# A change to a kernel

A Trainium2 kernel in Tile. Each change is traced through the code before it is run; then its result is given, and at the end why.

## The inputs

From the reference program:

~~~python
D_MODEL = 2048
BATCH = 1
SEQ = 256
DEPTH = 1
CTX_LEN = 256
GRID_W = 64
D_CONV = D_MODEL // 2
CONV_WIDTH = 31
CONV_PAD = (CONV_WIDTH - 1) // 2
D_HGRN = D_MODEL // 2
HGRN_HEAD_DIM = 128
HGRN_HEADS = D_HGRN // HGRN_HEAD_DIM
HGRN_CHUNK = 64
D_FF = 4 * D_MODEL
N_MOD = 6
EPS = 1e-6
D_IN = 5 * D_HGRN + 2 * D_CONV + 2 * D_MODEL
kernel_name = 'hybrid_conformer_hgrn2_diffusion_block'
_drawn_inputs = setup_inputs
def setup_inputs(seed: int = 0) -> dict:
    key = jax.random.key(seed)
    ks = jax.random.split(key, 24)
    f32 = jnp.float32
    def nrm(k, shape, scale):
        return jax.random.normal(k, shape, f32) * scale
    def gain(k, shape):
        return 1.0 + 0.05 * jax.random.normal(k, shape, f32)
    return {
        'x': nrm(ks[0], (BATCH, SEQ, D_MODEL), 1.0),
        'c': nrm(ks[1], (BATCH, D_MODEL), 1.0),
        'ctx': nrm(ks[2], (BATCH, CTX_LEN, D_MODEL), 1.0),
        'c_ctx': nrm(ks[3], (D_MODEL,), 1.0),
        'w_mod': nrm(ks[4], (DEPTH, D_MODEL, N_MOD * D_MODEL), 0.5 * D_MODEL ** -0.5),
        'b_mod': nrm(ks[5], (DEPTH, N_MOD * D_MODEL), 0.02),
        'norm_pre_mix': gain(ks[6], (DEPTH, D_MODEL)),
        'norm_post_mix': gain(ks[7], (DEPTH, D_MODEL)),
        'norm_pre_mlp': gain(ks[8], (DEPTH, D_MODEL)),
        'norm_post_mlp': gain(ks[9], (DEPTH, D_MODEL)),
        'w_in': nrm(ks[10], (DEPTH, D_MODEL, D_IN), D_MODEL ** -0.5),
        'conv_dw_w': nrm(ks[11], (DEPTH, CONV_WIDTH, D_CONV), CONV_WIDTH ** -0.5),
        'conv_dw_b': nrm(ks[12], (DEPTH, D_CONV), 0.02),
        'conv_ln_g': gain(ks[13], (DEPTH, D_CONV)),
        'conv_ln_b': nrm(ks[14], (DEPTH, D_CONV), 0.02),
        'conv_pw_w': nrm(ks[15], (DEPTH, D_CONV, D_MODEL), D_CONV ** -0.5),
        'hgrn_lb_logits': nrm(ks[16], (2, DEPTH + 1, D_HGRN), 0.5),
        'hgrn_norm_g': gain(ks[17], (DEPTH, D_HGRN)),
        'hgrn_out_w': nrm(ks[18], (DEPTH, D_HGRN, D_MODEL), D_HGRN ** -0.5),
        'w_out': nrm(ks[19], (DEPTH, D_MODEL, D_MODEL), D_MODEL ** -0.5),
        'mlp_w1': nrm(ks[20], (DEPTH, D_MODEL, D_FF), D_MODEL ** -0.5),
        'mlp_w2': nrm(ks[21], (DEPTH, D_FF, D_MODEL), D_FF ** -0.5),
    }
def setup_inputs(seed=0):
    import zlib
    import numpy as np
    out = dict(_drawn_inputs(seed))
    spreads = {}
    factors = {'ctx': 5.557,
     'c_ctx': 6.981,
     'norm_pre_mix': 3.022,
     'norm_post_mix': 3.584,
     'norm_pre_mlp': 3.554,
     'norm_post_mlp': 3.82,
     'conv_dw_b': 20.792,
     'conv_ln_g': 23.655,
     'conv_ln_b': 61.48,
     'hgrn_lb_logits': 6.371,
     'hgrn_norm_g': 5.442}
    for name, (base, spread) in spreads.items():
        noise = np.random.default_rng([zlib.crc32(name.encode()), seed]).standard_normal(out[name].shape)
        drawn = base * np.exp(spread * noise) if base else spread * noise
        out[name] = __import__('jax').numpy.asarray(drawn.astype(out[name].dtype))
    for name, factor in factors.items():
        out[name] = (out[name] * factor).astype(out[name].dtype)
    return out
~~~

## The kernel

This version passes the check below. Parts that the changes do not touch are left out, as marked.

~~~python
import collections
from contextlib import ExitStack
import numpy as np
import concourse.bass as bass
import concourse.tile as tile
from concourse import mybir
F32 = mybir.dt.float32
F32R = mybir.dt.float32r
I32 = mybir.dt.int32
U8 = mybir.dt.uint8
AF = mybir.ActivationFunctionType
ALU = mybir.AluOpType
P = 128
T = 256
D = 2048
KT = D // P
DH = 1024
NH = 8
CW = 31
PAD = 15
GW = 64
ROWS = T // GW
EPS = 1e-6
TW = 1024
PAGE = 1024
NPAGE = 29
AHEAD = 4
LAST = 3
FIRST = 3
END = 6
WARM = 28
PB = 4
LIVE = 3
RAWS = 5
KP = 12
WHOLE = 2
FETCH = 13
_PACK = [("c", 16), ("cc", 16), ("bmod", 96), ("g_pm", 16), ("g_pl", 16),
         ("dww", 8 * CW), ("dwb", 8), ("lng", 8), ("lnb", 8), ("lbl", 32), ("hng", 8), ("ident", 128)]
_OFF = {}
# ... lines 41 to 44 left out
NPACK = _o
LEVELS = (1, 2, 4, 8, 16, 32)
class Stream:
    def __init__(self, kn):
        self.kn = kn
        self.items = []
        self.done = 0
        self.behind = []
        self.ready = collections.deque()
        self.raws = collections.deque()
        self.dma = None
    def add(self, ap, paged=False):
        self.items.append((ap, None, paged))
    def add_whole(self, ap, paged=False):
        self.items.append((ap, "whole", paged))
    def add_gemv(self, ap, fn):
        self.items.append((ap, fn, False))
    def fetch(self):
        ap, fn, paged = self.items[self.done + len(self.raws)]
        kn = self.kn
        if fn == "whole" and paged:
            raw = kn.page(F32, "rawpage")[:, :TW]
        else:
            raw = kn.wp.tile([P, TW], F32, name="raw", tag="raw", bufs=RAWS)
        with ExitStack() as after:
            if kn.queued is not None and self.dma is not None:
                after.enter_context(kn.tc.issue_after(self.dma.ins))
            self.dma = kn.nc.sync.dma_start(raw, ap)
        self.raws.append(raw)
    def fetch_to(self, n):
        while len(self.raws) < n:
            out = [fn == "whole" and paged for _, fn, paged in self.items[self.done:self.done + len(self.raws) + 1]]
            if out.count(False) > RAWS or out.count(True) > FETCH - RAWS:
                return
            self.fetch()
    def whole(self):
        self.fetch_to(1)
        self.done += 1
        return self.raws.popleft()
    def prepare(self, behind=()):
# ... lines 85 to 87 left out
        raw = self.raws.popleft()
        kn = self.kn
        nc = kn.nc
        if fn is not None:
            with kn.tc.issue_after(kn.los[-1].ins):
                fn(raw)
# ... lines 94 to 96 left out
        else:
            hi = kn.wp.tile([P, TW], F32R, name="whi", tag="whi", bufs=AHEAD)
            lo = kn.wp.tile([P, TW], F32R, name="wlo", tag="wlo", bufs=AHEAD)
        with ExitStack() as after:
            for ins in self.behind[0] if self.behind else ():
                after.enter_context(kn.tc.issue_after(ins.ins))
            self.behind = self.behind[1:]
            kn.his.append(nc.scalar.activation(out=hi, in_=raw, func=AF.Copy))
            for ins in behind:
                after.enter_context(kn.tc.issue_after(ins.ins))
            kn.los.append(nc.vector.tensor_tensor(lo, raw, hi.bitcast(F32), op=ALU.subtract))
        self.ready.append((hi, lo))
    def next(self, ahead=AHEAD):
        while len(self.ready) < ahead and self.done < len(self.items):
            self.prepare()
        while ahead > 1 and self.done < len(self.items) and self.items[self.done][1] is not None:
            self.prepare()
        return self.ready.popleft()
class Kernel:
    def __init__(self, ctx, tc, a, out):
# ... lines 117 to 120 left out
        self.wp = ctx.enter_context(tc.tile_pool(name="wp", bufs=1))
        self.pg = ctx.enter_context(tc.tile_pool(name="pg", bufs=1))
        self.sp = ctx.enter_context(tc.tile_pool(name="sp", bufs=1))
        self.cp = ctx.enter_context(tc.tile_pool(name="cp", bufs=1))
        self.dr = ctx.enter_context(tc.tile_pool(name="dr", bufs=1, space=bass.MemoryType.DRAM))
        self.ps = ctx.enter_context(tc.tile_pool(name="ps", bufs=1, space=bass.MemoryType.PSUM))
# ... lines 127 to 129 left out
        self.queued = None
        self.room = True
    def push(self, gen):
        self.bg.append(gen)
        return gen
    def pump(self, us):
        self.credit = max(self.credit, min(self.credit + us, 2.5))
        for gen in list(self.bg)[:LIVE]:
            while self.credit > 0:
                try:
                    with self.tc.issue_after(self.los[-2].ins):
                        cost = next(gen)
                except StopIteration:
                    self.bg.remove(gen)
                    break
                if cost is None:
                    break
                self.credit -= cost
    def finish(self, gen):
        while gen in self.bg:
            self.credit = 100.0
            self.pump(0.0)
        self.credit = 0.0
    def pe(self, fn, *args, **kw):
        with ExitStack() as after:
            if self.queued:
                after.enter_context(self.tc.issue_after(self.queued[-1]))
            ins = fn(*args, **kw)
        if self.queued is not None:
            self.queued.append(ins.ins)
        return ins
    def page(self, dt, name):
        return self.pg.tile([P, PAGE], dt, name=name, tag="page", bufs=NPAGE)
    def bank(self):
        return self.ps.tile([P, 512], F32, name="bank", tag="bank", bufs=8)
    def small(self, n, name):
        if n <= T:
            return self.sp.tile([P, T], F32, name=name, tag="t1", bufs=7)[:, :n]
        if n <= 512:
            return self.sp.tile([P, 512], F32, name=name, tag="t2", bufs=5)[:, :n]
        return self.page(F32, name)[:, :n]
    def at(self, pages, b, n=1):
        return pages[b // PB][:, (b % PB) * T:(b % PB + n) * T]
    def pages(self, n, dt, name):
        return [self.page(dt, f"{name}{j}") for j in range(n)]
    def parts(self, n, name):
        pages = [self.page(F32R, f"{name}{j}") for j in range(n // 2)]
        return [pages[b // 2][:, (b % 2) * 512:(b % 2 + 1) * 512] for b in range(n)]
    def operand(self, parts):
        return lambda k: (parts[k][:, :T], parts[k][:, T:], parts[k])
    def split_parts(self, src, parts, b, n):
        for j in range(n):
            self.split(src[:, j * T:(j + 1) * T], parts[b + j][:, :T], parts[b + j][:, T:])
    def total(self, acc, out):
        t = self.small(T, "terms")
        self.nc.scalar.copy(out=t, in_=acc[:, T:])
        self.nc.vector.tensor_tensor(out, acc[:, :T], t, op=ALU.add)
    def totals(self, accs, out):
        for j, acc in enumerate(accs):
            self.total(acc, out[:, j * T:(j + 1) * T])
        return out
    def split(self, src, hi, lo):
        return self.nc.scalar.activation(out=hi, in_=src, func=AF.Copy), self.nc.vector.tensor_tensor(lo, src, hi.bitcast(F32), op=ALU.subtract)
    def mm3(self, out, w, x, first, last):
        mm = self.nc.tensor.matmul
        self.pe(mm, out, w[0], x[0], start=first, stop=False)
        self.pe(mm, out, w[0], x[1], start=False, stop=False)
        self.pe(mm, out, w[1], x[0], start=False, stop=last)
    def mm2(self, bank, w, x, ks, nk):
        nc = self.nc
        cut = lambda i: slice(i * P, (i + 1) * P)
        for i, k in enumerate(ks):
            nc.tensor.matmul(bank, w[0][:, cut(i)], x(k)[2], start=(k == 0), stop=False)
        for i, k in enumerate(ks):
            nc.tensor.matmul(bank[:, T:], w[1][:, cut(i)], x(k)[0], start=False, stop=(k == nk - 1))
    def mm3r(self, out, x, w, first, last):
        mm = self.nc.tensor.matmul
        self.pe(mm, out, x[0], w[0], start=first, stop=False)
        self.pe(mm, out, x[0], w[1], start=False, stop=False)
        self.pe(mm, out, x[1], w[0], start=False, stop=last)
    def blocks(self, n, x, nk, evac, us, group=2, first=0):
        for b0 in range(first, first + n, group):
            accs = []
            for j in range(group):
                accs.append(self.bank())
                for h in range(nk // 8):
                    hi, lo = self.stream.next()
                    self.mm2(accs[j], (hi, lo), x, range(8 * h, 8 * h + 8), nk)
                    if h < nk // 8 - 1 or j < group - 1:
                        self.pump(us)
            evac(b0, accs)
            self.pump(us)
    def tokens(self, x, evac, us, end=False, nk=KT, groups=2, pairs=False, pre=None, halves=False, begin=None, turnwise=False, keep=False):
        order = [(tb, j) for j in range(2) for tb in range(2)] if pairs else [(tb, j) for tb in range(2) for j in range(2)]
        def banks(g):
            accs = [self.bank() for _ in range(4)]
            def part(w, k, tb, j):
                xh, xl = x(k)[:2]
                t, c = slice(tb * P, (tb + 1) * P), slice(j * 512, (j + 1) * 512)
                self.mm3r(accs[2 * tb + j], (xh[:, t], xl[:, t]), (w[0][:, c], w[1][:, c]), k == 0, k == (nk - END if end and g == groups - 1 and halves and (tb, j) == order[-1] else nk) - 1)
            return accs, part
        ahead = nk // 2 if turnwise else 0
        begun = []
        for g in range(groups if ahead else 0):
            self.room = not keep
            begun.append(banks(g))
            for k in range(ahead):
                if pre is not None:
                    pre(g, k)
                w = self.stream.next(AHEAD)
# ... lines 240 to 242 left out
        for g in range(groups):
            last = end and g == groups - 1
            n = nk - (END if last else LAST)
            self.room = not keep
            accs, part = begun[g] if ahead else banks(g)
            for k in range(ahead, n):
                self.room = not keep or not ahead and 4 <= k < 7
                if pre is not None:
                    pre(g, k)
                w = self.stream.next(AHEAD)
# ... lines 253 to 255 left out
            ws = [self.stream.next(min(AHEAD, nk - k) if last else AHEAD) for k in range(n, nk)]
            if last and begin is not None:
                next(begin)
                for tb, j in order[:3]:
# ... lines 260 to 274 left out
            for tb, j in order:
                if last and halves and (tb, j) == order[-1]:
                    accs[-1] = [accs[-1]]
                    for h in range(2):
                        accs[-1].append(self.bank()[:, :T])
                        c = slice(j * 512 + h * T, j * 512 + (h + 1) * T)
                        for k, w in enumerate(ws):
                            xh, xl = x(n + k)[:2]
                            t = slice(tb * P, (tb + 1) * P)
                            self.mm3r(accs[-1][-1], (xh[:, t], xl[:, t]), (w[0][:, c], w[1][:, c]), k == 0, k == len(ws) - 1)
                    continue
                for k, w in enumerate(ws):
                    part(w, n + k, tb, j)
# ... lines 288 to 290 left out
    def cut(self, pages, tb, c):
        return pages[2 * tb + c // 2][:, (c % 2) * 512:(c % 2 + 1) * 512]
    def squares(self, out, src):
        junk = self.small(src.shape[-1], "junk")
        self.nc.scalar.activation(out=junk, in_=src, func=AF.Square, accum_out=out)
    def squares2(self, out, src):
        junk = self.small(512, "junk")
        h = src.shape[-1] // 2
        self.nc.scalar.activation(out=junk[:, :h], in_=src[:, :h], func=AF.Square, accum_out=out[:, 0:1])
        s = src[:, h:]
        self.nc.vector.scalar_tensor_tensor(junk[:, h:], s, 1.0, s, op0=ALU.mult, op1=ALU.mult, accum_out=out[:, 1:2])
    def rstd_tok(self, parts):
        r = self.cp.tile([P, 1], F32, name="rtok", tag="rtok", bufs=4)
        self.summed = self.nc.vector.tensor_reduce(r, parts, axis=mybir.AxisListType.X, op=ALU.add)
        return r, *self.rstd(r, r, 1.0 / D)
    def rstd(self, ms, out, scale):
        nc = self.nc
        sqrt = nc.scalar.activation(out=out, in_=ms, func=AF.Sqrt, scale=scale, bias=self.eps)
        return sqrt, nc.vector.reciprocal(out=out, in_=out)
    def run(self):
        nc, a = self.nc, self.a
        pack = self.cp.tile([P, NPACK], F32, name="pack")
# ... lines 313 to 315 left out
        self.ones = self.cp.tile([P, P], F32, name="ones")
        nc.vector.memset(self.ones, 1.0)
        self.ones_r = self.cp.tile([P, P], F32R, name="ones_r")
        nc.scalar.copy(out=self.ones_r, in_=self.ones)
        self.grow, self.grow_gen = {}, {}
        self.mean = self.cp.tile([P, P], F32, name="mean")
        nc.vector.memset(self.mean, 1.0 / DH)
        self.eps = self.cp.tile([P, 1], F32, name="eps")
        nc.vector.memset(self.eps, EPS)
        self.vp = []
        self.modv = self.cp.tile([P, 2 * KT], F32, name="modv")
        self.dot = self.cp.tile([P, 64], F32, name="dot")
# ... lines 328 to 331 left out
        sc = self.cp.tile([P, 32], F32, name="silu_c")
# ... lines 333 to 337 left out
        self.lb = self.cp.tile([P, 16], F32, name="lb")
        self.lbm = self.cp.tile([P, 16], F32, name="lbm")
        mx = self.cp.tile([P, 16], F32, name="lb_mx")
        e2 = self.cp.tile([P, 32], F32, name="lb_e")
# ... lines 342 to 352 left out
        for k in range(KT):
            if k < WHOLE:
                for t in range(KT // 4):
                    st.add_whole(a["wms"][KT // 4 * k + t], paged=True)
            else:
                st.add_whole(a["wmd"][k - WHOLE])
                if k % 4 == 0:
                    st.add(a["wf0"][k // 4])
                for t in range(KP // 4):
                    st.add_whole(a["wm0"][KP // 4 * (k - WHOLE) + t], paged=True)
            if k % 2 == 0:
                st.add(a["wi0"][k // 2])
# ... lines 365 to 369 left out
        for j in range(2):
            for b in range(32):
                gq.append((a["wmt"][j * 32 + b], lambda raw, j=j, b=b: self.dots(raw, j, b)))
        for i in range(2):
            for h in range(2):
                for k in range(KT):
                    gq.append((a["wm1"][(i * KT + k) * 2 + h], lambda raw, i=i, k=k, h=h: self.gemv(raw, i, k, h)))
        def gemv(n):
            for _ in range(n):
                if gq:
                    st.add_gemv(*gq.popleft())
        def w_in(b):
            for h in range(2):
                st.add(a["wi1"][2 * b + h])
# ... lines 384 to 408 left out
        def w1(q):
            for b in range(32):
                st.add(a["w1"][q * 32 + b], paged=q == 0 and 0 < b < FIRST)
                if b % 6 == 5:
                    gemv(1)
        def w2(q):
            for b in range(32):
                st.add(a["w2"][q * 32 + (b // 8 % 2 * 2 + b // 16) * 8 + b % 8], paged=q == 3 and 32 - END <= b < 32 - LAST)
                if b % 6 == 5:
                    gemv(1)
        for q in range(4):
            w1(q)
            w2(q)
        assert not gq
        bc = lambda r, n: r.rearrange("p (o t) -> p o t", o=1).broadcast_to([P, n, T])
        xt = [self.pages(4, F32, "x") for i in range(2)]
        xT = self.pages(8, F32, "xT")
        hp, hparts = [], [[], []]
        r4 = self.cp.tile([P, 4], F32, name="r4")
        first = self.cp.tile([P, 1], F32, name="first")
        ssq0 = self.cp.tile([P, 8], F32, name="ssq0")
# ... lines 430 to 435 left out
        for i in range(2):
            ps = self.bank()
            for n, k in enumerate(range(KP, KT)):
                self.pe(nc.tensor.transpose, out=ps[:, n * P:(n + 1) * P], in_=sc[:, i * KT + k:i * KT + k + 1].broadcast_to([P, P]), identity=v["ident"])
            nc.scalar.copy(out=srow[:, i * 512:(i + 1) * 512], in_=ps)
        st.fetch_to(FETCH)
        def block(k):
            return xT[k // 2][:, k % 2 * 512:(k % 2 + 1) * 512]
        def turn_inputs():
            junk = [self.page(F32, "junk")[:, :TW] for i in range(2)]
            square = [None, None]
            for h in range(2):
                for i in range(2):
# ... lines 449 to 454 left out
                    for k in range(8 * h, 8 * h + 8, 2):
# ... lines 456 to 465 left out
                        else:
                            with self.tc.issue_after(square[1].ins):
                                self.last = nc.scalar.copy(out=o, in_=pv)
            nc.vector.tensor_reduce(r4, ssq0.rearrange("p (t n) -> p t n", n=2), axis=mybir.AxisListType.X, op=ALU.add)
            self.rstd(r4, r4, 1.0 / D)
# ... lines 471 to 477 left out
        def normed(k, *behind):
            x = block(k)
            with ExitStack() as after:
                for ins in behind:
                    after.enter_context(self.tc.issue_after(ins.ins))
                self.last3 = nc.vector.tensor_tensor(x, x, rrow, op=ALU.mult)
        def hx(i):
            return self.operand(hparts[i])
        A = self.cp.tile([P, 2 * KT], F32, name="A")
        Av = A.rearrange("p (i k) -> p i k", i=2)
        B = self.cp.tile([P, 2 * KT], F32, name="B")
# ... lines 489 to 491 left out
        def both(k):
            pg = hp[k].rearrange("p (i s t) -> p s i t", i=2, s=2)
            return pg[:, 0], pg[:, 1]
        fq = collections.deque()
        bias1 = self.cp.tile([P, KT], F32, name="bias1")
# ... lines 497 to 510 left out
        def gates(accs):
            e = self.page(F32, "fg")
            for d, acc in enumerate(accs):
                o = e[:, 2 * d * T:2 * (d + 1) * T]
                if d:
                    o = bass.AP(o.tensor, o.offset + T, [o.ap[0], [-T, 2], [1, T]])
                    acc = acc.rearrange("p (i t) -> p i t", i=2)
                nc.scalar.activation(out=o, in_=acc, func=AF.Sigmoid)
            return e
# ... lines 520 to 559 left out
        def sums(k, *behind):
            if k < WHOLE:
                return None
            part = self.cp.tile([P, 4], F32, name="part", tag="part", bufs=2)
# ... lines 564 to 575 left out
        def parts(q, *behind, lo=()):
            st.behind = [behind]
            st.prepare(lo)
            q.append(st.ready.popleft())
# ... lines 580 to 630 left out
        masks = self.cp.tile([P, 6 * 64], U8, name="masks")
# ... lines 632 to 641 left out
        def ev_q(b, accs):
            acc = self.totals(accs, self.small(512, "sum"))
            sg = self.small(512, "sg")
            nc.scalar.activation(out=sg, in_=acc, func=AF.Sigmoid)
            nc.vector.scalar_tensor_tensor(self.at(self.qp, b, 2), acc, P ** -0.5, sg, op0=ALU.mult, op1=ALU.mult)
        self.blocks(8, hlat, KT, ev_q, 1.2)
        self.on = []
        self.osq = self.cp.tile([P, 2 * NH], F32, name="osq")
        self.ended = 0
# ... lines 651 to 669 left out
        def ev_cg(b, accs):
            acc = self.totals(accs, self.at(cgp, b, 2))
            nc.scalar.activation(out=acc, in_=acc, func=AF.Sigmoid)
# ... lines 673 to 675 left out
        RW = GW + 2 * PAD
# ... lines 677 to 681 left out
        def ev_cv(b, accs):
            acc = self.totals(accs, self.small(512, "sum"))
            sg = self.at(cgp, b, 2)
            if b < 4:
                for j in range(2):
                    nc.vector.tensor_tensor(uhv[b + j][:, :, PAD:PAD + GW], acc[:, j * T:(j + 1) * T].rearrange("p (r w) -> p r w", r=ROWS),
                                            sg[:, j * T:(j + 1) * T].rearrange("p (r w) -> p r w", r=ROWS), op=ALU.mult)
            else:
                nc.vector.tensor_tensor(uvv[:, b - 4:b - 2, :], acc.rearrange("p (b t) -> p b t", b=2), sg.rearrange("p (b t) -> p b t", b=2), op=ALU.mult)
# ... lines 691 to 694 left out
        def ev_g(tb, c, acc):
            s = self.sg[tb][:, c * 512:(c + 1) * 512]
            nc.scalar.activation(out=s, in_=acc, func=AF.Sigmoid)
            nc.vector.tensor_tensor(s, acc, s, op=ALU.mult)
# ... lines 699 to 702 left out
        def ev_gate(i):
            def ev(tb, c, acc):
                if c % 2 == 0:
                    gp[i][2 * tb + c // 2] = self.page(F32, "gate")
                nc.scalar.activation(out=self.cut(gp[i], tb, c), in_=acc, func=AF.Sigmoid)
            return ev
# ... lines 709 to 712 left out
        def ev_ho(tb, c, acc):
            y = self.cut(gp[1], tb, c)
            nc.vector.tensor_tensor(y, acc, y, op=ALU.mult)
# ... lines 716 to 718 left out
        def ev_pw(tb, c, acc):
            z, y = self.cut(gp[0], tb, c), self.cut(gp[1], tb, c)
            nc.vector.tensor_tensor(z, acc, z, op=ALU.mult)
            nc.vector.tensor_tensor(z, z, y, op=ALU.add)
        def turn_z():
            for k in range(0, KT, 2):
                ps = self.bank()
                for j in range(2):
                    o = (k + j) % 8 * P
                    for tb in range(2):
                        nc.tensor.transpose(out=ps[:, j * T + tb * P:j * T + (tb + 1) * P], in_=gp[0][2 * tb + k // 8][:, o:o + P], identity=v["ident"])
                self.split(ps, self.at(zh, k, 2), self.at(zl, k, 2))
                yield
        zturn = turn_z()
        def pre_pw(g, k):
            for _ in range(2 * (g == 1 and k > 2)):
                next(zturn)
        def pre_wo(g, k):
            if g == 0 and 2 < k < 7:
                next(zturn)
            if g == 0 and 7 < k < 12:
                j = k - 8
                with self.tc.issue_after(self.los[-1].ins):
                    nc.gpsimd.dma_start(xr[j][:, :TW], a["x"][(j // 2) * P:(j // 2 + 1) * P, (j % 2) * TW:(j % 2 + 1) * TW])
# ... lines 743 to 746 left out
        ssq = self.cp.tile([P, 9], F32, name="ssq")
        def gain_row(i, c):
            self.finish(self.grow_gen[i, c // 2])
            return self.grow[i, c // 2][:, (c % 2) * 512:(c % 2 + 1) * 512]
        ssq2 = self.cp.tile([P, 4], F32, name="ssq2")
        sx, sxy, syy = (self.cp.tile([P, n], F32, name=f"s{n}{m}") for m, n in enumerate((4, 4, 5)))
        A2 = self.cp.tile([P, KT], F32, name="A2")
        def gained(tb, c, acc):
            nc.vector.tensor_tensor(self.cut(yp, tb, c), acc, gain_row(0, c), op=ALU.mult)
        less, more = (self.cp.tile([P, 1], F32, name=f"sxx{n}") for n in range(2))
        def square(out, src):
            nc.vector.scalar_tensor_tensor(self.small(src.shape[-1], "junk"), src, 1.0, src, op0=ALU.mult, op1=ALU.mult, accum_out=out)
# ... lines 759 to 795 left out
        def dot(x, y, c):
            return nc.vector.scalar_tensor_tensor(self.small(512, "junk"), y, 2.0, x, op0=ALU.mult, op1=ALU.mult, accum_out=sxy[:, c:c + 1])
        def scale(tb, i, r, s=slice(0, 512)):
            return nc.vector.tensor_scalar(out=self.cut(yp, tb, i)[:, s], in0=self.cut(xr, tb, i)[:, s], scalar1=r, scalar2=None, op0=ALU.mult)
        def total(parts):
            out = self.cp.tile([P, 1], F32, name="total", tag="total", bufs=4)
            return out, nc.vector.tensor_reduce(out, parts, axis=mybir.AxisListType.X, op=ALU.add)
        def ev_last(x, y, q, acc):
# ... lines 804 to 814 left out
            t, u = (self.cp.tile([P, 1], F32, name=f"u{n}") for n in range(2))
# ... lines 816 to 818 left out
            r2 = self.cp.tile([P, 1], F32, name="r2")
# ... lines 820 to 824 left out
            self.diags = d2, d12
            def add(i, s, scaled=True):
                x1 = self.cut(xr, 1, i)[:, s]
                nc.vector.scalar_tensor_tensor(x1, self.cut(yp, 1, i)[:, s], r, x1, op0=ALU.mult, op1=ALU.add)
                return scaled and scale(1, i, r2, s)
# ... lines 830 to 842 left out
            def ev(tb, c, acc):
                if c % 2 == 0:
                    self.hidden[tb] = self.page(F32, "turned")
                r = self.small(512, "relu")
                nc.scalar.activation(out=r, in_=acc, func=AF.Relu)
                sq = self.small(512, "rsq")
                nc.scalar.activation(out=sq, in_=r, func=AF.Square)
                self.turn_blocks(self.hidden[tb], c % 2, sq)
                if (tb, c % 2) == (1, 1):
                    turns.setdefault(q, []).append(self.push(self.turn_hidden(hid, q, list(self.hidden))))
# ... lines 853 to 855 left out
        def gained2(yp, tb, c, s=slice(0, 512)):
            nc.vector.tensor_tensor(self.cut(yp, tb, c)[:, s], self.cut(y2, tb, c)[:, s], gain_row(1, c)[:, s], op=ALU.mult)
        def down(q):
            uh_, ul_ = hid[q]
            def pre(g, k):
                if (g, k) == (1, 6):
                    self.finish(turns[q][1])
            def ev(tb, c, acc):
# ... lines 864 to 869 left out
                if q < 3:
                    return
                if not end:
                    self.squares(ssq[:, 4 * tb + c:4 * tb + c + 1], y)
                    gained2(yp, tb, c)
# ... lines 875 to 889 left out
                for i in range(4):
                    x1, o = self.cut(xr, tb, i), self.out[tb * P:(tb + 1) * P, i * 512:(i + 1) * 512]
                    if end and i == 0:
                        halves = [(self.bank()[:, :T], slice(h * T, (h + 1) * T)) for h in range(2)]
                        for ps, s in halves:
                            nc.tensor.matmul(ps, v["ident"], x1[:, s], start=True, stop=False)
                        self.warm(10)
                        diag = self.small(P, "diag")
                        nc.scalar.activation(out=diag, in_=v["ident"], func=AF.Copy, scale=r)
                        for ps, s in halves:
                            nc.tensor.matmul(ps, diag, self.cut(yp, tb, i)[:, s], start=False, stop=True)
                        for ps, s in halves:
                            nc.scalar.copy(out=x1[:, s], in_=ps)
                            nc.scalar.dma_start(o[:, s], x1[:, s])
                        continue
                    for s in (slice(0, T), slice(T, 512)) if end and i in (1, 3) else (slice(0, 512),):
                        nc.vector.scalar_tensor_tensor(x1[:, s], self.cut(yp, tb, i)[:, s], r, x1[:, s], op0=ALU.mult, op1=ALU.add)
                        nc.sync.dma_start(o[:, s], x1[:, s])
            yp = self.pages(4, F32, "gained") if q == 3 else None
            self.tokens(lambda k: (self.at(uh_, k), self.at(ul_, k)), ev, 1.4, end=q == 3, halves=q == 3, pre=pre, turnwise=True, keep=True)
        for q in range(4):
            up(q)
            down(q)
    def first_up(self, y, x, A, B, h2):
# ... lines 914 to 918 left out
        def load(k, *behind, lo=()):
            st.behind = [behind] if behind else []
            st.prepare(lo)
            ws[k] = st.ready.popleft()
        def put(o, k, tb):
            return self.pe(nc.tensor.transpose, out=o, in_=y[2 * tb + k // 8][:, k % 8 * P:(k % 8 + 1) * P], identity=ident)
        def high(k, tb, ps):
            a, b = cols(k)
            return nc.scalar.activation(out=h2[k][:, toks[tb]], in_=ps, func=AF.Identity, scale=a, bias=b)
        def low(k, tb, t):
            return nc.vector.tensor_tensor(h2[k][:, T:][:, toks[tb]], t, h2[k][:, toks[tb]].bitcast(F32), op=ALU.subtract)
        def full(ps, k):
            a, b = cols(k)
            t = self.small(ps.shape[-1], "turned")
            return t, nc.scalar.activation(out=t, in_=ps, func=AF.Identity, scale=a, bias=b)
        def mm(k, tb, j, term):
            x_, w_ = ((0, 0), (0, 1), (1, 0))[term]
            self.pe(nc.tensor.matmul, accs[tb][j], h2[k][:, x_ * T:(x_ + 1) * T][:, toks[tb]], ws[k][w_][:, j * 512:(j + 1) * 512],
                    start=(k == 0 and term == 0), stop=(k == KT - 1 and term == 2))
        def row(k, tb, terms=(0, 1, 2)):
            for j in range(2):
                for term in terms:
                    mm(k, tb, j, term)
# ... lines 942 to 1007 left out
        for k in range(FIRST, KT):
# ... lines 1009 to 1018 left out
            if k == FIRST:
                load(k + 1, last, lo=[done])
            elif k < KT - 1:
                ws[k + 1] = st.next(min(AHEAD, 1 + (k - FIRST) // 2))
            for tb in range(2):
# ... lines 1024 to 1040 left out
    def split_at(self, src, parts, t):
        return self.split(src, parts[:, t], parts[:, T:][:, t])
    def turn_blocks(self, page, j, src):
        out = page[:, :TW].rearrange("p (j b r) -> p b j r", j=4, b=8)[:, 4 * j:4 * j + 4]
        self.nc.vector.transpose(out=out, in_=src.rearrange("p (b j r) -> p b j r", b=4, j=4))
    def turn_hidden(self, hid, q, pages):
# ... lines 1047 to 1049 left out
        for tb in range(2):
            back.append(self.swapped(pages[tb]))
        for _ in range(10):
            yield None
# ... lines 1054 to 1063 left out
    def warm(self, n=WARM):
        ps = self.bank()
        for _ in range(n):
            self.pe(self.nc.tensor.matmul, ps[:, :P], self.ones_r, self.ones_r, start=True, stop=True)
    def swapped(self, page):
        nc = self.nc
        there = self.dr.tile([P, TW], F32, name="there", tag="there", bufs=4)
        nc.gpsimd.dma_start(there, page[:, :TW])
        back = self.page(F32, "back")[:, :TW]
        for j in range(4):
            nc.gpsimd.dma_start(back[32 * j:32 * j + 32].rearrange("c (i f) -> c i f", i=4),
                                there[:, j * T:(j + 1) * T].rearrange("(i c) f -> c i f", i=4))
        return back
# ... lines 1077 to 1090 left out
    def dots(self, raw, j, b):
        nc = self.nc
        if b == 0:
            self.srow = self.silu_row()
        if (j, b) == (0, 20):
            self.load_row(1)
        nc.vector.scalar_tensor_tensor(raw, raw, 1.0, self.srow, op0=ALU.mult, op1=ALU.mult, accum_out=self.dot[:, 32 * j + b:32 * j + b + 1])
        if (j, b) == (1, 31):
            o = 3 * KT
            nc.vector.tensor_tensor(self.dot[:, 0:32], self.dot[:, 0:32], self.dot[:, 32:64], op=ALU.add)
            nc.vector.tensor_tensor(self.modv, self.dot[:, 0:32], self.v["bmod"][:, o:o + 32], op=ALU.add)
    def load_row(self, j):
        self.crow = self.page(F32, "silu_row")[:, :TW]
        with self.tc.issue_after(self.stream.dma.ins):
            self.nc.sync.dma_start(self.crow, self.a["crow"][j:j + 1, :].partition_broadcast(P))
    def silu_row(self):
        nc = self.nc
        row = self.crow
        for i in range(2):
            s = row[:, i * 512:(i + 1) * 512]
            t = self.small(512, "sig")
            nc.scalar.activation(out=t, in_=s, func=AF.Sigmoid)
            nc.vector.tensor_tensor(s, s, t, op=ALU.mult)
        return row
    def gain_row(self, acc, i, h):
# ... lines 1116 to 1119 left out
        yield None
        while not self.room:
            yield None
        nc.vector.tensor_tensor(acc[0:1, :], acc[0:1, :], b, op=ALU.add)
        parts = []
        for j in range(2):
            parts.append([self.sp.tile([P, 512], F32R, name="gpart", tag="t2", bufs=5) for i in range(2)])
# ... lines 1127 to 1139 left out
    def values(self, ch, hx, tiles, begun=None):
        nc = self.nc
        accs = [self.bank() for _ in range(4)]
        for kq in range(begun is not None, 8):
            hi, lo = tiles()
            for k2 in range(2):
                k = 2 * kq + k2
                s = slice(k2 * 512, (k2 + 1) * 512)
                cuts = [(accs[2 * i + tb], slice(tb * P, (tb + 1) * P), *hx(i)(k)[:2]) for i in range(2) for tb in range(2)]
                first, last = k == 2 * (begun is not None), k == KT - 1
                def small_terms(o, t, xl):
                    self.pe(nc.tensor.matmul, o, xl[:, t], hi[:, s], start=False, stop=last)
# ... lines 1152 to 1160 left out
            if kq == 7:
                self.vp.append(begun or self.pages(2, F32, f"v{ch}"))
                for i in range(2):
                    for tb in range(2):
# ... lines 1165 to 1167 left out
                        else:
                            nc.scalar.copy(out=v, in_=acc)
            yield
    def values_begun(self, hx, w):
        nc = self.nc
        pages = self.pages(2, F32, "v1")
        for i in range(2):
            accs = [self.bank() for _ in range(2)]
            for k in range(2):
                s = slice(k * 512, (k + 1) * 512)
                xh, xl = hx(i)(k)[:2]
                for tb in range(2):
                    t, o = slice(tb * P, (tb + 1) * P), accs[tb]
                    self.pe(nc.tensor.matmul, o, xh[:, t], w[0][:, s], start=(k == 0), stop=False)
                    self.pe(nc.tensor.matmul, o, xh[:, t], w[1][:, s], start=False, stop=False)
                    self.pe(nc.tensor.matmul, o, xl[:, t], w[0][:, s], start=False, stop=(k == 1))
            for tb in range(2):
                self.last4 = nc.scalar.copy(out=pages[i][:, tb * 512:(tb + 1) * 512], in_=accs[tb])
        return pages
    def head(self, h, e, vp):
        nc = self.nc
        ev = e[:, :TW].rearrange("p (i t) -> p i t", t=T)
        for d in range(2):
            s = e[:, 2 * d * T:2 * (d + 1) * T]
            nc.vector.tensor_scalar(out=s, in0=s, scalar1=self.lbm[:, 8 * d + h:8 * d + h + 1], scalar2=self.lb[:, 8 * d + h:8 * d + h + 1],
                                    op0=ALU.mult, op1=ALU.add)
        yield 0.7
        x6 = self.sp.tile([P, 6 * T], F32, name="x6", tag="x6", bufs=2)
        nc.scalar.activation(out=x6[:, 0:2 * T], in_=e[:, 0:2 * T], func=AF.Copy, scale=-1.0, bias=1.0)
        nc.scalar.activation(out=x6[:, 4 * T:6 * T], in_=e[:, 2 * T:4 * T], func=AF.Copy, scale=-1.0, bias=1.0)
        q = self.at(self.qp, h)
        nc.vector.tensor_tensor(x6[:, 2 * T:4 * T].rearrange("p (i t) -> p i t", t=T), ev[:, 2:0:-1, :],
                                q.rearrange("p (o t) -> p o t", o=1).broadcast_to([P, 2, T]), op=ALU.mult)
        ks = self.small(T, "ksum")
        nc.vector.tensor_tensor(ks, x6[:, T:2 * T], x6[:, 4 * T:5 * T], op=ALU.add)
        yield 1.0
        sc = self.small(512, "sc")
        sc4 = sc.rearrange("p (c t) -> p c t", c=4)
        near = sc[:, P:2 * P]
        near2 = near.rearrange("p (b t) -> p b t", b=2)
        def halves(o, step, n, m):
            return bass.AP(x6.tensor, x6.offset + o, [x6.ap[0], [2 * m, n // (2 * m)], [step + m, 2], [1, m]])
        def side(name, o, step, m):
            t = self.small(T, name)
            nc.scalar.copy(out=t.rearrange("p (n s m) -> p n s m", s=2, m=m), in_=halves(o, step, T, m))
            return t
        def decay(m):
            lo = x6[:, 0:3 * T].rearrange("p (n w) -> p n w", w=2 * m)[:, :, 0:m]
            hi = x6[:, 3 * T:6 * T].rearrange("p (n w) -> p n w", w=2 * m)[:, :, m:2 * m]
            d = e[:, 0:4 * T].rearrange("p (n w) -> p n w", w=2 * m)
            nb = 3 * T // (2 * m)
            no = T // (2 * m)
            nc.vector.tensor_tensor(lo, lo, d[:, 0:nb, m:m + 1].broadcast_to([P, nb, m]), op=ALU.mult)
            nc.vector.tensor_tensor(hi, hi, d[:, no:no + nb, 0:1].broadcast_to([P, nb, m]), op=ALU.mult)
            if m < 128:
                nc.vector.tensor_tensor(d[:, :, 0:1], d[:, :, 0:1], d[:, :, m:m + 1], op=ALU.mult)
        for levels in ((0, 1, 2), (4, 8, 16), (32, 64, 128)):
            ops = []
            for m in levels:
                if m == 0:
                    ops.append((m, ks, q))
                    continue
                if m == 128:
                    yield None
                    break
                left = side("left", T, 3 * T, m)
                right = None
                if m != levels[-1]:
                    right = side("right", 2 * T, T, m)
                ops.append((m, left, right))
                yield None
                if right is not None:
                    decay(m)
                    yield 1.2
            ps = self.bank()
            for n, (m, left, right) in enumerate(ops):
                for b in range(2):
                    for g in range(2):
                        o = b * P + g * 64
                        r = b * P + (1 - g) * 64 if m == 64 else o
                        nc.tensor.matmul(ps[64 * g:64 * g + 64, n * P + b * 64:n * P + b * 64 + 64], left[:, o:o + 64],
                                         right[:, r:r + 64] if right is not None else halves(2 * T + o, T, 64, m), start=True, stop=True)
            if levels[-1] == 128:
                far = self.bank()
                for b in range(2):
                    w = x6[:, T:T + P] if b == 0 else x6[:, 4 * T + P:5 * T]
                    r = x6[:, 3 * T + P:4 * T] if b == 0 else x6[:, 2 * T:2 * T + P]
                    nc.tensor.matmul(far[:, b * P:(b + 1) * P], w, r, start=True, stop=True)
            for n, (m, _, _) in enumerate(ops):
                pv = ps[:, n * P:(n + 1) * P].rearrange("p (b t) -> p b t", b=2)
                if m == 0:
                    nc.scalar.copy(out=near, in_=ps[:, n * P:(n + 1) * P])
                elif m == 64:
                    for g in range(2):
                        nc.scalar.copy(out=sc4[64 * g:64 * g + 64, 0::3, 64 - 64 * g:128 - 64 * g], in_=pv[64 * g:64 * g + 64])
                else:
                    i = LEVELS.index(m)
                    nc.vector.copy_predicated(near2, self.masks[:, i:i + 1, :].broadcast_to([P, 2, 64]), pv)
            if levels[-1] == 128:
                for g in range(2):
                    nc.scalar.copy(out=sc4[64 * g:64 * g + 64, 0::3, 64 * g:64 * g + 64], in_=near2[64 * g:64 * g + 64])
                nc.scalar.copy(out=sc4[:, 1:3, :], in_=far[:, :T].rearrange("p (b t) -> p b t", b=2))
            decay(levels[-1])
            yield 1.8
        yield None
        pt = self.bank()
        for j, o in enumerate((0, P, 5 * T, 5 * T + P)):
            nc.tensor.transpose(out=pt[:, j * P:(j + 1) * P], in_=x6[:, o:o + P], identity=self.v["ident"])
        kt = self.small(512, "kt")
        nc.scalar.copy(out=kt, in_=pt)
        yield None
        c = (h % 4) * P
        ps = self.bank()
        for d in range(2):
            for tb in range(2):
                nc.tensor.matmul(ps[:, d * P:(d + 1) * P], kt[:, (2 * d + tb) * P:(2 * d + tb + 1) * P],
                                 vp[1][:, tb * 512 + c:tb * 512 + c + P], start=(tb == 0), stop=(tb == 1))
        st = self.small(T, "state")
        nc.scalar.copy(out=st, in_=ps[:, 0:T])
        yield None
        po = self.bank()
        for tb in range(2):
            o = po[:, tb * P:(tb + 1) * P]
            for d in range(2):
                nc.tensor.matmul(o, x6[:, (3 - d) * T + tb * P:(3 - d) * T + (tb + 1) * P], st[:, d * P:(d + 1) * P], start=(d == 0), stop=False)
            for sb in range(2):
                nc.tensor.matmul(o, sc[:, sb * T + tb * P:sb * T + (tb + 1) * P], vp[0][:, sb * 512 + c:sb * 512 + c + P], start=False, stop=(sb == 1))
        if h % PB == 0:
            self.on.append(self.page(F32, "o"))
        o = self.at(self.on, h)
        nc.scalar.copy(out=o, in_=po[:, :T])
        for tb in range(2):
            junk = self.small(P, "junk")
            nc.scalar.activation(out=junk, in_=o[:, tb * P:(tb + 1) * P], func=AF.Square, accum_out=self.osq[:, 2 * h + tb:2 * h + tb + 1])
        self.ended += 1
    def readout(self, j):
        nc = self.nc
        while self.ended < 4 * (j + 1):
            yield None
        r = self.osq[:, 8 * j:8 * j + 8]
# ... lines 1308 to 1323 left out
    def conv(self, uhv, uvv):
# ... lines 1325 to 1348 left out
        def sums(src):
            red = self.small(512, "lnred")
            for j in range(2):
                nc.vector.tensor_reduce(red[:, j * T:(j + 1) * T], kt_(src[j]).rearrange("p b t -> p t b"), axis=mybir.AxisListType.X, op=ALU.add)
            return red
        def mean(red):
            m = self.bank()
            for j in range(2):
                nc.tensor.matmul(m[:, :T], self.mean, red[:, j * T:(j + 1) * T], start=(j == 0), stop=(j == 1))
            return m
# ... lines 1359 to 1364 left out
        mu = self.small(T, "lnmu")
        nc.scalar.copy(out=mu, in_=m[:, :T])
        for j in range(2):
            nc.vector.tensor_tensor(kt_(y[j]), kt_(y[j]), bc(mu), op=ALU.subtract)
# ... lines 1369 to 1393 left out
_IN = [("pack", (P, NPACK), F32), ("x", (T, D), F32), ("ctx", (T, D), F32), ("bgain", (4, TW), F32), ("gain", (4, TW), F32), ("masks", (P, 6 * 64), I32),
       ("wms", (WHOLE * KT // 4, P, TW), F32), ("wm0", ((KT - WHOLE) * KP // 4, P, TW), F32), ("wmd", (KT - WHOLE, P, TW), F32), ("crow", (2, TW), F32), ("wmt", (64, P, TW), F32), ("wm1", (64, P, TW), F32), ("wi0", (16, P, TW), F32), ("wf0", (4, P, TW), F32), ("wi1", (80, P, TW), F32),
       ("wi2", (80, P, TW), F32),        ("wpw", (16, P, TW), F32), ("who", (16, P, TW), F32), ("wo", (32, P, TW), F32), ("w1", (128, P, TW), F32), ("w2", (128, P, TW), F32)]
def _masks():
    s, t = np.arange(P)[:, None] % 64, np.arange(64)[None, :]
    out = []
    for m in LEVELS:
        out.append((s // (2 * m) == t // (2 * m)) & (s // m != t // m))
    return np.concatenate([o.astype(np.int32) for o in out], axis=1)
def kernel(x, c, ctx, c_ctx, w_mod, b_mod, norm_pre_mix, norm_post_mix, norm_pre_mlp, norm_post_mlp,
# ... lines 1404 to 1409 left out
    def cb(w):
        w = f(w)
        kt, n = w.shape[0] // P, w.shape[1] // P
        return w.reshape(kt // 8, 8, P, n, P).transpose(3, 0, 2, 1, 4).reshape(-1, P, TW)
    def rows(w):
        n = w.shape[0] // P
        return w.reshape(n, P, 2, TW).transpose(2, 0, 1, 3).reshape(-1, P, TW)
    def row(w):
        w = f(w)
        return w.reshape(8, 2, P, w.shape[1] // 512, 512).transpose(3, 0, 2, 1, 4).reshape(-1, P, TW)
    def by_block(w):
        n = w.shape[0] // P
        return w.reshape(n // 4, 4, P, 2, KT, P)[:, :, :, ::-1].transpose(4, 0, 2, 1, 3, 5).reshape(-1, P, TW)
# ... lines 1423 to 1455 left out
    a = {n: nc.dram_tensor(n, s, dt, kind="ExternalInput").ap() for n, s, dt in _IN}
    out = nc.dram_tensor("out", (T, D), F32, kind="ExternalOutput").ap()
# ... lines 1458 to 1463 left out
~~~

## The check

Each version is built for the chip and then run in the instruction-level simulator with its race detector on. The run must end, and the outputs must be finite and agree with the reference within bounds. A version can fail by a data race, a semaphore race, a deadlock, NaN or inf, wrong values, a read of memory that it has not written, or a refusal by the build. The simulator fills memory that was never written with NaN and refuses most reads of bytes that still belong to an earlier tile. Tile gives a tile its slot at its first write; tiles of one tag take their slots in the order in which the code first writes them, while other ready work may be reordered; a deadlock over slots is found when the kernel is built.

## Change 1, to the kernel above

~~~diff
--- before.py
+++ after.py
@@ -164,7 +164,7 @@
         return self.ps.tile([P, 512], F32, name="bank", tag="bank", bufs=8)
     def small(self, n, name):
         if n <= T:
-            return self.sp.tile([P, T], F32, name=name, tag="t1", bufs=7)[:, :n]
+            return self.sp.tile([P, T], F32, name=name, tag="t1", bufs=11)[:, :n]
         if n <= 512:
             return self.sp.tile([P, 512], F32, name=name, tag="t2", bufs=5)[:, :n]
         return self.page(F32, name)[:, :n]
@@ -1221,38 +1221,32 @@
             nc.vector.tensor_tensor(hi, hi, d[:, no:no + nb, 0:1].broadcast_to([P, nb, m]), op=ALU.mult)
             if m < 128:
                 nc.vector.tensor_tensor(d[:, :, 0:1], d[:, :, 0:1], d[:, :, m:m + 1], op=ALU.mult)
-        for levels in ((0, 1, 2), (4, 8, 16), (32, 64, 128)):
+        for levels in ((0, 1, 2, 4), (8, 16, 32, 64)):
             ops = []
             for m in levels:
                 if m == 0:
                     ops.append((m, ks, q))
-                    continue
-                if m == 128:
+                elif m == 64:
+                    ops.append((m, None, None))
+                else:
+                    left = side("left", T, 3 * T, m)
+                    right = side("right", 2 * T, T, m) if m != levels[-1] else None
+                    ops.append((m, left, right))
                     yield None
-                    break
-                left = side("left", T, 3 * T, m)
-                right = None
-                if m != levels[-1]:
-                    right = side("right", 2 * T, T, m)
-                ops.append((m, left, right))
-                yield None
-                if right is not None:
-                    decay(m)
-                    yield 1.2
+                    if right is not None:
+                        decay(m)
+                        yield 1.2
+            yield None
             ps = self.bank()
             for n, (m, left, right) in enumerate(ops):
                 for b in range(2):
                     for g in range(2):
                         o = b * P + g * 64
-                        r = b * P + (1 - g) * 64 if m == 64 else o
-                        nc.tensor.matmul(ps[64 * g:64 * g + 64, n * P + b * 64:n * P + b * 64 + 64], left[:, o:o + 64],
-                                         right[:, r:r + 64] if right is not None else halves(2 * T + o, T, 64, m), start=True, stop=True)
-            if levels[-1] == 128:
-                far = self.bank()
-                for b in range(2):
-                    w = x6[:, T:T + P] if b == 0 else x6[:, 4 * T + P:5 * T]
-                    r = x6[:, 3 * T + P:4 * T] if b == 0 else x6[:, 2 * T:2 * T + P]
-                    nc.tensor.matmul(far[:, b * P:(b + 1) * P], w, r, start=True, stop=True)
+                        if m == 64:
+                            w, r = x6[:, T + o + 3 * T * g:][:, :64], x6[:, 2 * T + b * P + (1 - g) * (T + 64):][:, :64]
+                        else:
+                            w, r = left[:, o:o + 64], right[:, o:o + 64] if right is not None else halves(2 * T + o, T, 64, m)
+                        nc.tensor.matmul(ps[64 * g:64 * g + 64, n * P + b * 64:n * P + b * 64 + 64], w, r, start=True, stop=True)
             for n, (m, _, _) in enumerate(ops):
                 pv = ps[:, n * P:(n + 1) * P].rearrange("p (b t) -> p b t", b=2)
                 if m == 0:
@@ -1260,15 +1254,21 @@
                 elif m == 64:
                     for g in range(2):
                         nc.scalar.copy(out=sc4[64 * g:64 * g + 64, 0::3, 64 - 64 * g:128 - 64 * g], in_=pv[64 * g:64 * g + 64])
+                        nc.scalar.copy(out=sc4[64 * g:64 * g + 64, 0::3, 64 * g:64 * g + 64], in_=near2[64 * g:64 * g + 64])
                 else:
                     i = LEVELS.index(m)
                     nc.vector.copy_predicated(near2, self.masks[:, i:i + 1, :].broadcast_to([P, 2, 64]), pv)
-            if levels[-1] == 128:
-                for g in range(2):
-                    nc.scalar.copy(out=sc4[64 * g:64 * g + 64, 0::3, 64 * g:64 * g + 64], in_=near2[64 * g:64 * g + 64])
-                nc.scalar.copy(out=sc4[:, 1:3, :], in_=far[:, :T].rearrange("p (b t) -> p b t", b=2))
             decay(levels[-1])
-            yield 1.8
+            yield 1.9
+        yield None
+        far = self.bank()
+        for b in range(2):
+            w = x6[:, T:T + P] if b == 0 else x6[:, 4 * T + P:5 * T]
+            r = x6[:, 3 * T + P:4 * T] if b == 0 else x6[:, 2 * T:2 * T + P]
+            nc.tensor.matmul(far[:, b * P:(b + 1) * P], w, r, start=True, stop=True)
+        nc.scalar.copy(out=sc4[:, 1:3, :], in_=far[:, :T].rearrange("p (b t) -> p b t", b=2))
+        decay(128)
+        yield 1.2
         yield None
         pt = self.bank()
         for j, o in enumerate((0, P, 5 * T, 5 * T + P)):
~~~

### Trace

1. Hunks in order.
 - `small`: tag "t1" goes from 7 to 11 slots of [P, 256] F32.
 - Level loop: groups (0,1,2), (4,8,16), (32,64,128) become (0,1,2,4), (8,16,32,64). Level 64 gets no side tiles, and a `yield None` now stands before `ps = self.bank()`.
 - Matmuls: level 64 reads x6 directly; ps now holds four 128-column parts.
 - Evacuation: the copies of near2 into the diagonal of sc4 move into the m == 64 branch.
 - The far product moves out of the loop with its own bank, its copy and `decay(128)`.

2. Do the new operands of level 64 name the same bytes? The old left tile was `side("left", T, 3 * T, 64)`, so left[128b+64s+i] = x6[T + 128b + s(3T+64) + i]. The new w starts at T + o + 3Tg = T + 128b + 64g + 3Tg. For b=0,g=0 that is 256; for b=0,g=1 it is 1088, and the old form gives 256+832 = 1088. For b=1,g=1 both give 1216. The stationary operands match.

3. The old right was `halves(2T, T, T, 64)` read at r = 128b + (1-g)64, which is x6[2T + 128b + (1-g)(T+64)]. The new start is `2 * T + b * P + (1 - g) * (T + 64)`. For g=0,b=0 it is 512+320 = 832, for g=1,b=0 it is 512, for g=0,b=1 it is 960. These are the old addresses, and the last run ends at 1024, inside the 1536 columns. Both are [128, 64] F32 in SBUF, contiguous, and output starts on partitions 0 and 64. They are legal for TensorE.

4. Is x6 in the right decay state at each level? First group: m=0 uses ks and q, which no decay touches. m=1 copies left and right, then decay(1). m=2 the same, then decay(2). m=4 copies left only; right is None, so the matmul reads `halves(2 * T + o, T, 64, 4)`, dims [8,8],[260,2],[1,4], 64 elements, the same selection as a right copy. decay(4) comes after those matmuls in code. Second group: 8, 16, 32 copy both sides because levels[-1] is 64, and decay(32) runs before the level 64 entry. Matmuls for 64 read x6 after decay(32) and before `decay(levels[-1])` = decay(64). The old code copied the level 64 sides at exactly that point.

5. The new `yield None` lies between the last copy and ps. Can something change x6 there? x6 belongs to this generator alone, and only its own decays write it. Reads before the later in-place multiply are ordered by Tile's WAR tracking on the tile.

6. PSUM: n runs 0..3, so the last columns are 3*128 + 64 + 64 = 512, exactly one bank. Each matmul has start=True, stop=True, and nothing is accumulated. The Trainium skill's PSUM page says `first_mm` clears bits and not data, so a later start in the same quadrant leaves earlier parts intact. All 128 partitions of each part are written by g=0 and g=1.

7. Evacuation in the first group: n=0 copies to near, then predicated copies for 1, 2, 4 with LEVELS.index 0, 1, 2. Second group: indices 3, 4, 5 for 8, 16, 32, then n=3 is m=64. When it copies near2 into sc4, are all masks applied? Yes, ops order puts 64 last. near2 is sc columns 128..255, which is sc4[:,1]; the destinations are c = 0 and 3, so no overlap with the source.

8. For g=0 the level 64 part fills columns 64..127 of c=0,3 and the diagonal 0..63; for g=1 the reverse. All of c=0,3 is written on each half. The far copy then writes c=1,2, destroying near only after it was read. All of sc is therefore written before the final product reads it.

9. far reads x6 after decay(64), as before, and decay(128) follows. With m=128: w=256, nb=3, no=1; d blocks 0..2 at column 128 and blocks 1..3 at column 0. The `m < 128` branch is skipped. The transposes and the state product come after it. The far bank is released by its own copy, with no yield between, so it does not raise the bank count held across yields.

10. Slots of t1. The first group holds ks, two pairs and left4: 6. The second group holds three pairs: 6. The old peaks were 4, 5, 4. Can heads together exceed 11? x6 has bufs=2 and lives until the output product, so at most two heads can hold side tiles without a slot cycle on x6 itself. Two at their peak would be 12, and `total` needs one more for "terms". The pump serves the older head first and caps credit at 2.5, while a level with decay costs 1.2; the second head advances only on what the first leaves.

11. The old worst pair, 5+5 = 10, also exceeded its 7 slots, so coinciding peaks were not reached by that version's order. The growth is 1 per head at the peak, with somewhat longer holds, against 4 added slots. To fail, both heads need at least 5 live. The pushing lines are left out, so this closes as unlikely, not impossible. t2 holds sc as before; the peak of t2 does not grow, though its hold is slightly longer by one `None`.

12. Space: page 29*4096 = 118784; raw 5*4096 = 20480; whi and wlo 32768; t1 11*1024 = 11264; t2 5*2048 = 10240; x6 2*6144 = 12288. Sum 205824. Printed cp tiles: pack 2400, ones/ones_r/mean 1536, masks 384, and the small ones, rounded to 32 bytes each, 2080; together 6400. Total 212224 against about 212,800 (about 208 KiB per the Trainium skill's SBUF page). The spare is about 600 bytes, less the tiles on left-out lines. The growth of 4096 bytes fits the printed sum but tightly.

13. Engines: copies into sc stay on ScalarE and predicated copies on VectorE, both reading ps. The bank is shared by two engines, and Tile serializes same-bank pairs within a tensor. The new ScalarE near2 read follows the VectorE write of near2, a tracked dependency on sc.

14. Weighing: the arithmetic is identical level for level, and the riskiest new access, x6 at level 64, is closed by the address equality of steps 2 and 3 and by `decay(levels[-1])` coming after it. The remaining risks are a refusal for space, with about 600 bytes of spare less unseen tiles, and then a slot cycle on t1. Neither is shown by printed lines. The forecast is a pass with moderate confidence.

Verdict before the run: it passes the check (chance of passing: 69 in 100).

### Result

The version deadlocked.

~~~text
DeadlockException: Deadlock detected!
Tile x6_3375 (needed by I-3376, InstActivation from kernel.py::1196) is waiting for a slot of tag 'x6' (without tag= or offset=, a tile's tag is its name) of pool 'sp' (bufs=2); all of that tag's slots are held by x6_2895, x6_3188.
Tile whi_3621 (needed by I-3623, InstActivation from kernel.py::104) is waiting for a slot of tag 'whi' (without tag= or offset=, a tile's tag is its name) of pool 'wp' (bufs=4); all of that tag's slots are held by whi_3333, whi_3389, whi_3480, whi_3531.
Tile raw_3828 (needed by I-3829, InstDMACopy from kernel.py::72) is waiting for a slot of tag 'raw' (without tag= or offset=, a tile's tag is its name) of pool 'wp' (bufs=5); all of that tag's slots are held by raw_3619, raw_3676, raw_3682, raw_3685, raw_3747.
If the tiles on a line above must be live at the same time, raise bufs= for their tag or give some of them another tag.
  line 1458, in kernel: with tile.TileContext(nc) as tc, ExitStack() as ctx_:
~~~

## Trying a fix

The first line of the message is the root. `x6_3375`, a third head's tile, waits while `x6_2895` and `x6_3188` hold both slots; the `whi` and `raw` lines follow from it. `LIVE` is 3, so a third head may write x6 before the first has written its remaining steps. Its `ks` (t1) then precedes the first head's `st` (t1) in tag order. It needs `x6_3375`, which needs the first head's output product, which needs `st`. Only pacing prevented this. The loose `yield None` before `ps` doubles the one after m=4 and makes 12 handovers, against 11, and the cost per head falls from 13.1 to 12.7. That extra handover likely set it off. A repair can hold each x6 back until the head two earlier has ended; `self.ended` counts this without more SBUF.

~~~diff
--- before.py
+++ after.py
@@ -1193,4 +1193,6 @@
                                     op0=ALU.mult, op1=ALU.add)
         yield 0.7
+        while self.ended < h - 1:
+            yield None
         x6 = self.sp.tile([P, 6 * T], F32, name="x6", tag="x6", bufs=2)
         nc.scalar.activation(out=x6[:, 0:2 * T], in_=e[:, 0:2 * T], func=AF.Copy, scale=-1.0, bias=1.0)
~~~

Head h writes x6 only after h-1 heads have written their last use, so no third x6 can stand before the work that frees a slot, provided heads are pushed in ascending order, as `self.on` suggests. Earlier heads stay ahead in `bg`, so the wait ends. No memory is added. The risks are gate pages held longer by a waiting head, and t1, where two heads at six tiles each would want 12 of 11 slots. These could show as a second deadlock. Chance of passing: 66 in 100.

The patched version passed the check.

The run confirms that holding head h until h-1 heads have ended removes the deadlock; the patched version was not run on a chip. The patch cures the fault for the check and keeps all of change 1. It gives up the overlap of a third head's x6 work with the first head's tail. That heads are pushed in ascending order, and that the extra `yield None` set the fault off, were guesses at left-out lines or unprinted order; no run tested either alone. The message names waits on x6, `whi` and `raw` only; that the third head's `ks` stood ahead of the first head's `st` is read from the code of `head`, and that only pacing had prevented it is read without the lines that push the heads.

## Why change 1 failed

Tiles of one tag are first written in the order in which the code writes them. Work that depends on a tile still waiting for a slot must therefore not come first in the order of another tag, ahead of a tile of that tag which must be written before the slot can be freed, when the other tag's slots are given in that order. The rule is Tile's, and the build applies it. Before the change no printed line enforced it: in the printed code only the pacing of `pump` could keep a third head back, with `LIVE` at 3 already.

On a chip. The build stops while the instructions are being ordered, so no program exists and nothing reaches a chip.

The trace in hindsight. Step 10 went wrong. It wrote "x6 has bufs=2 and lives until the output product, so at most two heads can hold side tiles without a slot cycle on x6 itself", and so named the fault that occurred, but used it only as a bound on t1. A slot count does not stop Python from writing the third head's first write into the program; it only makes that write wait. The step never asked what keeps a third head from its first write, and its account of `pump` followed only a first and a second head. `[:LIVE]` in `pump` and `if cost is None: break` show that a third can be stepped.

Step 5 looked at the new `yield None` only for changes to x6's bytes, not for the turn it hands on. Step 14 named a slot cycle on t1 as the slot risk, where the tag that ran out was x6. Step 11 also inferred from the old version's pass that peaks did not coincide, which no printed line shows. Its claim that `sc` is held longer by one `None` is false: `sc` gets its slot at its first write, after the first group's matmuls, and from there to the output product the old code has nine `yield None` and the new code eight. The address equalities of steps 2 and 3 and the decay order of step 4 hold, and the patched version keeps those lines.

To carry over. When a change adds or moves yields in generators that run interleaved, compare how many may be live with the bufs of each tag that a generator holds across its yields, and find the line that keeps the next one from its first write; bufs itself is not that line.
